# MoE gate/up weight streaming: loading two experts' weights in halves, with reworked semaphore counts

A Trainium2 kernel in raw Bass, reviewed for correctness before it was run.

## The reference

~~~python
import math
import jax, jax.numpy as jnp
from jax import lax
import numpy as np
D_MODEL = 1024
BATCH = 1
SEQ = 512
DEPTH = 2
N_MIXERS = 2
RMS_EPS = 1e-6
NEG_INF = -1e30
A_HEADS = 16
A_KV_HEADS = 4
A_HEAD_DIM = D_MODEL // A_HEADS
A_WINDOW = 128
A_BLOCK = 128
A_IN = (A_HEADS + 2 * A_KV_HEADS) * A_HEAD_DIM
B_HEADS = 8
B_HEAD_DIM = D_MODEL // B_HEADS
B_CONV = 4
B_CHUNK = 64
B_IN = 4 * D_MODEL + 4 * B_HEADS
N_GROUPS = 4
EXPERTS_PER_GROUP = 8
N_EXPERTS = N_GROUPS * EXPERTS_PER_GROUP
TOP_K = 2
D_EXPERT = D_MODEL // 4
kernel_name = "hybrid_swa_gdn_hmoe_encoder"
def rmsnorm(x, g):
    xf = x.astype(jnp.float32)
    y = xf * lax.rsqrt(jnp.mean(xf * xf, axis=-1, keepdims=True) + RMS_EPS) * g.astype(jnp.float32)
    return y.astype(x.dtype)
def l2norm(x):
    return x * lax.rsqrt(jnp.sum(x * x, axis=-1, keepdims=True) + RMS_EPS)
def alibi_slopes(n_heads):
    return np.array([2.0 ** (-8.0 * (h + 1) / n_heads) for h in range(n_heads)], np.float32)
def windowed_attention(h, w_in, q_gain, k_gain, sink, w_out):
    B, S, _ = h.shape
    H, G, dh, BLK = A_HEADS, A_KV_HEADS, A_HEAD_DIM, A_BLOCK
    R = H // G
    nb = S // BLK
    proj = h @ w_in
    q, k, v = jnp.split(proj, [H * dh, (H + G) * dh], axis=-1)
    q = rmsnorm(q.reshape(B, S, H, dh), q_gain)
    k = rmsnorm(k.reshape(B, S, G, dh), k_gain)
    v = v.reshape(B, S, G, dh)
    qb = q.reshape(B, nb, BLK, G, R, dh)
    pad = ((0, 0), (BLK, BLK), (0, 0), (0, 0))
    kp = jnp.pad(k, pad).reshape(B, nb + 2, BLK, G, dh)
    vp = jnp.pad(v, pad).reshape(B, nb + 2, BLK, G, dh)
    kw = jnp.concatenate([kp[:, :-2], kp[:, 1:-1], kp[:, 2:]], axis=2)
    vw = jnp.concatenate([vp[:, :-2], vp[:, 1:-1], vp[:, 2:]], axis=2)
    scores = jnp.einsum('bnqgrd,bnkgd->bngrqk', qb, kw,
                        preferred_element_type=jnp.float32) * (dh ** -0.5)
    qi = np.arange(BLK)
    kj = np.arange(3 * BLK)
    dist = np.abs(BLK + qi[:, None] - kj[None, :]).astype(np.float32)
    s_abs = (np.arange(nb)[:, None] - 1) * BLK + kj[None, :]
    mask = (dist <= A_WINDOW)[None] & ((s_abs >= 0) & (s_abs < S))[:, None, :]
    slopes = alibi_slopes(H).reshape(G, R)
    alibi = -slopes[:, :, None, None] * dist[None, None]
    scores = jnp.where(mask[None, :, None, None], scores + alibi[None, None], NEG_INF)
    sink_b = sink.astype(jnp.float32).reshape(1, 1, G, R, 1, 1)
    m = jnp.maximum(jnp.max(scores, axis=-1, keepdims=True), sink_b)
    p = jnp.exp(scores - m)
    attn = p / (jnp.sum(p, axis=-1, keepdims=True) + jnp.exp(sink_b - m))
    out = jnp.einsum('bngrqk,bnkgd->bnqgrd', attn.astype(vw.dtype), vw)
    return out.reshape(B, S, H * dh) @ w_out
def short_conv(u, w):
    K, C = w.shape
    return lax.conv_general_dilated(u, w[:, None, :].astype(u.dtype), window_strides=(1,),
                                    padding=[(K // 2, K - 1 - K // 2)],
                                    dimension_numbers=('NWC', 'WIO', 'NWC'),
                                    feature_group_count=C)
def gated_delta_chunked(q, k, v, g, beta):
    B, H, S, dk = q.shape
    dv = v.shape[-1]
    C = B_CHUNK
    nc = S // C
    q = q * (dk ** -0.5)
    q, k, v = (t.reshape(B, H, nc, C, t.shape[-1]) for t in (q, k, v))
    g = g.reshape(B, H, nc, C)
    beta = beta.reshape(B, H, nc, C)
    gc = jnp.cumsum(g, axis=-1)
    tril = jnp.tril(jnp.ones((C, C), bool))
    strict = jnp.tril(jnp.ones((C, C), bool), -1)
    diff = gc[..., :, None] - gc[..., None, :]
    decay = jnp.where(tril, jnp.exp(jnp.where(tril, diff, 0.0)), 0.0)
    kb = k * beta[..., None]
    L = jnp.where(strict, jnp.einsum('bhnid,bhnjd->bhnij', kb, k) * decay, 0.0)
    a_mat = L + jnp.eye(C, dtype=L.dtype)
    rhs = jnp.concatenate([v * beta[..., None], kb * jnp.exp(gc)[..., None]], axis=-1)
    sol = lax.linalg.triangular_solve(a_mat, rhs, left_side=True, lower=True, unit_diagonal=True)
    u, w = sol[..., :dv], sol[..., dv:]
    intra = jnp.where(tril, jnp.einsum('bhnid,bhnjd->bhnij', q, k) * decay, 0.0)
    q_dec = q * jnp.exp(gc)[..., None]
    k_dec = k * jnp.exp(gc[..., -1:] - gc)[..., None]
    chunk_decay = jnp.exp(gc[..., -1])
    def step(state, xs):
        q_i, k_i, u_i, w_i, a_i, d_i = xs
        v_new = u_i - jnp.einsum('bhck,bhkv->bhcv', w_i, state)
        o_i = jnp.einsum('bhck,bhkv->bhcv', q_i, state) + jnp.einsum('bhcs,bhsv->bhcv', a_i, v_new)
        state = state * d_i[..., None, None] + jnp.einsum('bhck,bhcv->bhkv', k_i, v_new)
        return state, o_i
    xs = tuple(jnp.moveaxis(t, 2, 0) for t in (q_dec, k_dec, u, w, intra, chunk_decay))
    state0 = jnp.zeros((B, H, dk, dv), jnp.float32)
    _, o = lax.scan(step, state0, xs)
    return jnp.moveaxis(o, 0, 2).reshape(B, H, S, dv)
def gated_deltanet(h, w_in, conv_w, a_log, dt_bias, o_gain, w_out):
    B, S, D = h.shape
    H, dk = B_HEADS, B_HEAD_DIM
    proj = h @ w_in
    qkv, z, a, b = jnp.split(proj, [3 * D, 4 * D, 4 * D + 2 * H], axis=-1)
    qkv = jax.nn.silu(short_conv(qkv, conv_w))
    q, k, v = jnp.split(qkv, 3, axis=-1)
    def heads(t):
        return t.reshape(B, S, H, dk).transpose(0, 2, 1, 3).astype(jnp.float32)
    q, k, v = l2norm(heads(q)), l2norm(heads(k)), heads(v)
    a = a.astype(jnp.float32).reshape(B, S, 2, H).transpose(2, 0, 3, 1)
    b = b.astype(jnp.float32).reshape(B, S, 2, H).transpose(2, 0, 3, 1)
    A = jnp.exp(a_log.astype(jnp.float32))[:, None, :, None]
    g = -A * jax.nn.softplus(a + dt_bias.astype(jnp.float32)[:, None, :, None])
    beta = jax.nn.sigmoid(b)
    o_fwd = gated_delta_chunked(q, k, v, g[0], beta[0])
    def flip(t):
        return jnp.flip(t, axis=2)
    o_bwd = flip(gated_delta_chunked(flip(q), flip(k), flip(v), flip(g[1]), flip(beta[1])))
    o = (o_fwd + o_bwd).transpose(0, 2, 1, 3)
    o = rmsnorm(o, o_gain) * jax.nn.silu(z.reshape(B, S, H, dk).astype(jnp.float32))
    return o.reshape(B, S, D).astype(h.dtype) @ w_out
def hierarchical_moe(h, w_group, b_group, w_expert, b_expert, w_gate, w_up, w_down):
    B, S, D = h.shape
    t = h.reshape(B * S, D)
    g_logits = (t @ w_group).astype(jnp.float32) + b_group.astype(jnp.float32)
    g_prob, g_idx = lax.top_k(jax.nn.softmax(g_logits, axis=-1), 1)
    e_logits = ((t @ w_expert).astype(jnp.float32) + b_expert.astype(jnp.float32)
                ).reshape(-1, N_GROUPS, EXPERTS_PER_GROUP)
    e_sel = jnp.take_along_axis(e_logits, g_idx[:, :, None], axis=1)[:, 0]
    e_prob, e_idx = lax.top_k(jax.nn.softmax(e_sel, axis=-1), TOP_K)
    gate = g_prob * e_prob / jnp.sum(e_prob, axis=-1, keepdims=True)
    expert_id = g_idx * EXPERTS_PER_GROUP + e_idx
    combine = jnp.sum(jax.nn.one_hot(expert_id, N_EXPERTS, dtype=jnp.float32) * gate[..., None], axis=1)
    hid = jax.nn.silu(jnp.einsum('td,edf->tef', t, w_gate)) * jnp.einsum('td,edf->tef', t, w_up)
    hid = hid * combine[..., None].astype(hid.dtype)
    return jnp.einsum('tef,efd->td', hid, w_down).reshape(B, S, D)
def setup_inputs(seed: int = 0) -> dict:
    key = jax.random.key(seed)
    ks = jax.random.split(key, 24)
    n_a = (DEPTH + 1) // 2
    n_b = DEPTH // 2
    f32 = jnp.float32
    def nrm(k, shape, fan_in):
        return jax.random.normal(k, shape, f32) * fan_in ** -0.5
    def gain(k, shape):
        return 1.0 + 0.02 * jax.random.normal(k, shape, f32)
    dt = jnp.exp(jax.random.uniform(ks[12], (n_b, 2, B_HEADS), f32, math.log(1e-3), math.log(1e-1)))
    return {
        "x": jax.random.normal(ks[0], (BATCH, SEQ, D_MODEL), f32),
        "norm_mix": gain(ks[1], (DEPTH, D_MODEL)),
        "norm_ffn": gain(ks[2], (DEPTH, D_MODEL)),
        "attn_w_in": nrm(ks[3], (n_a, D_MODEL, A_IN), D_MODEL),
        "attn_q_gain": gain(ks[4], (n_a, A_HEAD_DIM)),
        "attn_k_gain": gain(ks[5], (n_a, A_HEAD_DIM)),
        "attn_sink": 0.5 * jax.random.normal(ks[6], (n_a, A_HEADS), f32),
        "attn_w_out": nrm(ks[7], (n_a, A_HEADS * A_HEAD_DIM, D_MODEL), A_HEADS * A_HEAD_DIM),
        "gdn_w_in": nrm(ks[8], (n_b, D_MODEL, B_IN), D_MODEL),
        "gdn_conv": nrm(ks[9], (n_b, B_CONV, 3 * D_MODEL), B_CONV),
        "gdn_a_log": jnp.log(jax.random.uniform(ks[10], (n_b, 2, B_HEADS), f32, 1.0, 16.0)),
        "gdn_dt_bias": dt + jnp.log(-jnp.expm1(-dt)),
        "gdn_o_gain": gain(ks[11], (n_b, B_HEAD_DIM)),
        "gdn_w_out": nrm(ks[13], (n_b, D_MODEL, D_MODEL), D_MODEL),
        "moe_w_group": nrm(ks[14], (DEPTH, D_MODEL, N_GROUPS), D_MODEL),
        "moe_b_group": 0.01 * jax.random.normal(ks[15], (DEPTH, N_GROUPS), f32),
        "moe_w_expert": nrm(ks[16], (DEPTH, D_MODEL, N_EXPERTS), D_MODEL),
        "moe_b_expert": 0.01 * jax.random.normal(ks[17], (DEPTH, N_EXPERTS), f32),
        "moe_w_gate": nrm(ks[18], (DEPTH, N_EXPERTS, D_MODEL, D_EXPERT), D_MODEL),
        "moe_w_up": nrm(ks[19], (DEPTH, N_EXPERTS, D_MODEL, D_EXPERT), D_MODEL),
        "moe_w_down": nrm(ks[20], (DEPTH, N_EXPERTS, D_EXPERT, D_MODEL), D_EXPERT),
    }
def reference(x, norm_mix, norm_ffn, attn_w_in, attn_q_gain, attn_k_gain, attn_sink, attn_w_out,
              gdn_w_in, gdn_conv, gdn_a_log, gdn_dt_bias, gdn_o_gain, gdn_w_out,
              moe_w_group, moe_b_group, moe_w_expert, moe_b_expert, moe_w_gate, moe_w_up, moe_w_down):
    for i in range(DEPTH):
        h = rmsnorm(x, norm_mix[i])
        j = i // N_MIXERS
        if i % N_MIXERS == 0:
            x = x + windowed_attention(h, attn_w_in[j], attn_q_gain[j], attn_k_gain[j],
                                       attn_sink[j], attn_w_out[j])
        else:
            x = x + gated_deltanet(h, gdn_w_in[j], gdn_conv[j], gdn_a_log[j], gdn_dt_bias[j],
                                   gdn_o_gain[j], gdn_w_out[j])
        h = rmsnorm(x, norm_ffn[i])
        x = x + hierarchical_moe(h, moe_w_group[i], moe_b_group[i], moe_w_expert[i], moe_b_expert[i],
                                 moe_w_gate[i], moe_w_up[i], moe_w_down[i])
    return x
_drawn_inputs = setup_inputs
def setup_inputs(seed=0):
    import zlib
    import numpy as np
    out = dict(_drawn_inputs(seed))
    spreads = {}
    factors = {'attn_k_gain': 2.669, 'gdn_o_gain': 2.962, 'moe_b_group': 2.872, 'attn_sink': 3.303}
    for name, (base, spread) in spreads.items():
        noise = np.random.default_rng([zlib.crc32(name.encode()), seed]).standard_normal(out[name].shape)
        drawn = base * np.exp(spread * noise) if base else spread * noise
        out[name] = __import__('jax').numpy.asarray(drawn.astype(out[name].dtype))
    for name, factor in factors.items():
        out[name] = (out[name] * factor).astype(out[name].dtype)
    return out
~~~

## The kernel before

This version passed the check below.

Parts that the change does not touch are left out, as marked.

~~~python
import numpy as np
import concourse.bass as bass
from concourse import mybir
from concourse.alu_op_type import AluOpType as ALU
from contextlib import ExitStack
F32 = mybir.dt.float32
F32R = mybir.dt.float32r
I32 = mybir.dt.int32
ACT = mybir.ActivationFunctionType
AX = mybir.AxisListType.X
P = 128
D = 1024
SEQ = 512
TT = SEQ // P
KC = D // P
EPS = 1e-6
PANEL = 512
A_HEADS, A_KV, A_DH = 16, 4, 64
A_IN = (A_HEADS + 2 * A_KV) * A_DH
BAND = 3 * P
SCORES = 12
FAR = 1e32
B_HEADS, B_DK = 8, 128
B_IN = 4 * D + 4 * B_HEADS
GROUPS, PER_GROUP = 4, 8
EXPERTS = GROUPS * PER_GROUP
F = D // 4
FC = F // P
SLOTS = 64
HALF = D // 2
PASSES = -(-SEQ // SLOTS)
ROWS = PASSES * SLOTS
NOBODY = 60000
RING = 3
AHEAD = 4
EARLY = 2
SLOT = (2 * KC * F) + FC * D
REPEL = -1e30
def build(nc, ap, out):
    ctx = ExitStack()
    with ctx:
        def sb(name, shape, dt=F32):
            return ctx.enter_context(nc.sbuf_tensor(name, shape, dt))
        def sem(name):
            return ctx.enter_context(nc.semaphore(name))
        def dram(name, shape):
            return nc.dram_tensor(name, shape, F32, kind="Internal").ap()
# ... lines 48 to 51 left out
        SHARED = (("ht", [P, KC, SEQ]), ("gain", [P, 2, D]), ("ring", [P, RING, SLOT]), ("arena", [P, 18432]))
        with ExitStack() as scope:
            ht, gain, ring, arena = [scope.enter_context(nc.sbuf_tensor(n, shape, F32)) for n, shape in SHARED]
# ... lines 55 to 64 left out
        bank = [ctx.enter_context(nc.psum_tensor(f"bank{i}", [P, PANEL], F32)) for i in range(8)]
        def cut(at, *shape):
            size = int(np.prod(shape))
            view = arena[:, at:at + size]
            if len(shape) == 2:
                view = view.rearrange("p (a b) -> p a b", a=shape[0])
# ... lines 71 to 83 left out
        GU_SLOTS, DN_SLOTS = 7, 8
        gu_full = [sem(f"gu_full{i}") for i in range(GU_SLOTS)]
        dn_full = [sem(f"dn_full{i}") for i in range(DN_SLOTS)]
        panel_full = [sem(f"panel_full{i}") for i in range(2)]
        PANELS_A = 5
        PAIR = 2 * KC * PANEL
        flat_ring = [v[:, :, :].rearrange("p r n -> p (r n)") for v in (ring, ring_r)]
        Q_AT = 17408 - 4096
        gain2 = arena[:, 17408:18432]
        SPLIT = (0, 1, 3, 4)
# ... lines 94 to 96 left out
        def ht_high(k, half):
            if k != 3:
                at = (Q_AT - 2048, Q_AT + 2048)[half] if k == 0 else 4096 + half * 2048
                part = arena_r[:, at:at + 2048]
            elif half:
                part = gain_r[:, :, :].rearrange("p a n -> p (a n)")
            else:
                part = flat_ring[True][:, 2 * PAIR:]
            return part.rearrange("p (c n) -> p c n", c=4)
        def ht_parts(k, c, cols):
            return (ht_high(k, c // 4)[:, c % 4, cols], ht_r[:, c, cols])
# ... lines 108 to 114 left out
        GB = PANELS_A
        PANELS = list(range(GB + 10))
        LOW_BY = {n: "pool" if GB < n < GB + 7 else "dve" for n in PANELS}
        def low_count(n):
            return 4 * sum(1 for m in PANELS if m < n and LOW_BY[m] == LOW_BY[n])
        def split_high(act, n, quarters=range(4)):
            for q in quarters:
# ... lines 122 to 149 left out
        def split_done(pe, n, c):
            if c % 2 == 0:
                pe.wait_ge(panel_low[LOW_BY[n]], low_count(n) + c // 2 + 1)
        GU = 2 * KC * F
        ARENA_SLOT = 8960
        DN = FC * D
        in_ring = lambda at, size: flat_ring[False][:, at:at + size]
        gu_home = [arena[:, ARENA_SLOT:ARENA_SLOT + GU], in_ring(PAIR, GU), in_ring(PAIR + GU, GU), in_ring(0, GU),
                   ht[:, :, :].rearrange("p c n -> p (c n)"), hn[:, :, :].rearrange("p t n -> p (t n)"),
                   x[:, :, :].rearrange("p t n -> p (t n)")]
        X_HOME, GAIN2_HOME = 6, 7
        spare = sb("spare", [P, DN])
        dn_home = [arena[:, ARENA_SLOT + GU:ARENA_SLOT + SLOT], in_ring(2 * PAIR, DN), spare[:, :],
                   arena[:, 2 * D:2 * D + DN], in_ring(GU, DN), in_ring(GU + DN, DN),
                   gain[:, :, :].rearrange("p w n -> p (w n)"), arena[:, 18432 - DN:18432]]
        GU_LATE, DN_LATE = 3, 2
        GU_OF = [e % GU_SLOTS for e in range(EXPERTS - 4)] + [0, 3, 4, 5]
        DN_OF = [e % DN_SLOTS for e in range(EXPERTS - 1)] + [0]
        def gate_up(slot):
            return gu_home[slot].rearrange("p (w c m) -> p w c m", w=2, c=KC)
        def down(slot):
            return dn_home[slot].rearrange("p (m n) -> p m n", m=FC)
        def nth_use(of, l, e):
            return l * of.count(of[e]) + of[:e].count(of[e]) + 1
        def user_before(of, e):
            return max((k for k in range(e) if of[k] == of[e]), default=None)
        const_in = sem("const_in")
        CONSTS_IN, GDN_CONSTS_IN = 16 * 13, 16 * 25
        x_in = [sem(f"rows_in{t}") for t in range(TT)]
        gain_in = [sem("gain_mix_in"), sem("gain_ffn_in")]
        consts = sem("consts")
        ln = {n: sem(f"norm_{n}") for n in ("squared", "mean", "root", "rows")}
        tp = {n: sem(f"turn_{n}") for n in ("turned", "act", "dve")}
        TPN = [0, 2, 3, 5]
        chain = {e: sem(f"{e}_chain") for e in ("dve", "act", "pool")}
        table_in = [sem(f"table_in{l}") for l in range(2)]
        class Order:
            def __init__(self, eng, s):
                self.eng, self.s, self.n, self.base = eng, s, 0, 0
            def mark(self, ins):
                ins.then_inc(self.s, 1)
                self.n += 1
                return self.base + self.n
            def wait(self, value):
                self.eng.wait_ge(self.s, value)
            def step(self, ins):
                self.wait(self.mark(ins))
        def square_rows(act, t):
            act.activation(hn[:, t, :], x[:, t, :], ACT.Square,
# ... lines 199 to 341 left out
        a = {n: sem("a_" + n) for n in (
            "proj", "proj_free", "squares", "sums", "roots", "unit", "qk_turned", "qk_copied",
            "scores", "biased", "bias", "negmax", "weights", "sink_less", "sink_w", "w_turned", "w_act", "w_dve",
            "values", "heads")}
        IN_ORDER = [2, 0, 1]
        UNITS_A, PAIRS_A = TT * A_HEADS, A_HEADS // 2
# ... lines 348 to 361 left out
        def attention_pe(pe):
# ... lines 363 to 387 left out
            for k in range(UNITS_A // 2 + 6):
# ... lines 389 to 410 left out
                for u in (2 * k - 10, 2 * k - 9):
                    if 0 <= u < UNITS_A:
                        hp, head, keys = pair_of(u), head_of(u), blocks(block_of(u))
                        pe.wait_ge(a["w_dve" if u % 2 else "w_act"], u // 2 + 1)
                        if u % 8 == 0 and hp >= 2:
                            pe.wait_ge(a["heads"], hp - 1)
                        for j, kb in enumerate(keys):
                            last = pe.matmul(bank[5 + hp % 2][:, u % 8 * A_DH:(u % 8 + 1) * A_DH],
# ... lines 419 to 486 left out
        def attention_dve(dve, o):
            o.step(dve.scalar_tensor_tensor(out=dist, in0=dist, scalar=-1.0, in1=dist, op0=ALU.mult, op1=ALU.max))
            unit = 0
            def finish(hp):
# ... lines 491 to 496 left out
                dve.tensor_tensor(hn[:, :, hp * P:(hp + 1) * P].rearrange("p n (e d) -> p n e d", e=2),
                                  bank[5 + hp % 2][:, :].rearrange("p (n e d) -> p n e d", n=TT, e=2),
                                  by_block(row_sum[:, 2, g]).unsqueeze(3).to_broadcast([P, TT, 2, A_DH]),
                                  ALU.mult).then_inc(a["heads"], 1)
            def squares(i, t):
                    j, u = IN_ORDER[i], 4 * i + t
                    heads = 4 if j == 2 else 8
                    dve.wait_ge(a["squares"], u + 1)
                    o.wait(o.mark(dve.tensor_reduce(head_ss[:, u, 0, 0:heads],
                                      square[:, u % 2, 0:heads * A_DH].rearrange("p (h d) -> p h d", d=A_DH),
                                      AX, ALU.add)))
# ... lines 508 to 588 left out
        def attention_pool(pool):
            def root(u):
                heads = 4 if u < 4 else 8
                pool.wait_ge(a["sums"], u + 1)
                pool.tensor_tensor(head_ss[:, u, 2, 0:heads], head_ss[:, u, 1, 0:heads], mhalf[:, 0:heads],
                                   ALU.pow).then_inc(a["roots"], 1)
            for u in range(8):
# ... lines 596 to 603 left out
        DIRS, LEVELS = 2, 7
        TOP, HB = LEVELS - 1, P // 2
        SIDES = (slice(0, HB), slice(HB, P))
        MASKS = 7
        MASKS_AT = 15360
# ... lines 609 to 622 left out
        move = sb("move", [P, LEVELS])
        mask_bits, masks_made = consts, a["heads"]
        def incl_of(d):
            return incl[:, d, :]
# ... lines 627 to 667 left out
        at_xgt = ml.at
        xgt = ml.take(RING, KC * SLOTS)
        gated = ml.take(F // 2)
        at_hidden = ml.at
        hidden = ml.take(RING, F // 2)
        hidden_t = ml.take(RING, 2 * SLOTS)
        at_y = ml.at
        y_out = ml.take(RING, HALF)
        y_in = [cut(2 * D * t, 2, D) for t in range(TT)]
        ml.at = 2 * D * TT
# ... lines 678 to 692 left out
        assert ml.at <= ARENA_SLOT and ARENA_SLOT + SLOT <= MASKS_AT
        at_slot = cut(at_xgt, 2, TT, P)
        entries = cut(at_y, 2, TT, 2 * EXPERTS)
        picks = [cut(at_y + (1 + k) * HALF, TT, EARLY * SLOTS) for k in range(2)]
        key = cut(at_hidden, TT, EXPERTS)
        oh_sum = cut(at_hidden + TT * EXPERTS, TT, EXPERTS)
        masked = cut(at_hidden + 2 * TT * EXPERTS, 2, TT, EXPERTS)
        nobody = sb("nobody", [P, EXPERTS * ROWS * 2 // P])
        pos_i = sb("pos_i", [P, 2, TT], I32)
        idx_i = sb("idx_i", [P, 2, EXPERTS], I32)
        idx_st = sb("idx_st", [P, 1, 2], I32)
        most_i = sb("most_i", [P, 1], I32)
        late_dma = [sem(f"late_dma{l}") for l in range(2)]
        late_weights = [sem(f"late_weights{l}") for l in range(2)]
        late_step = [sem(f"late_step{l}") for l in range(2)]
        PER = dict(most=1, stored=16 * TT, routed=TT, logits=TT, pool_c=1, dve=2, exp_g=1, exp_e=1, onehots=1,
                   ranks=1, pos=1, placed=2 * TT, lists=1, idx=1, combined=TT)
        PER.update({n: EXPERTS for n in ("st", "turned", "xgt", "up", "silu", "hidden", "hid_turned", "hid_t",
                                         "y_sum", "y_copied")})
        s = {n: sem("moe_" + n) for n in PER}
        xg_full = [sem(f"xg_full{i}") for i in range(AHEAD)]
        y_stored = [sem(f"y_stored{i}") for i in range(RING)]
        y_back = x_in
        y_sent = x_in + gu_full[0:TT]
        Y_SENT = [16 + 32] * TT + [2 * 32 * GU_OF.count(i) for i in range(TT)]
        pick = dict(made=a["bias"], rows=a["sink_less"], kept=a["sink_w"])
        PICK = dict(made=A_HEADS, rows=PAIRS_A, kept=PAIRS_A)
        def slot_uses(l, s):
            return sum(1 for e in range(EXPERTS) if e % RING == s) * l
        def rows_in(l, e):
            made = e % AHEAD < EARLY
            return 16 * ((EXPERTS // AHEAD - made) * l + e // AHEAD + 1 - made)
        def moe_constants(pool, l, o):
            pool.iota(revs, [[-1, EXPERTS]], base=64, channel_multiplier=0,
                      allow_small_or_imprecise_dtypes=True)
            pool.iota(base, [[ROWS, EXPERTS]], base=0, channel_multiplier=0,
                      allow_small_or_imprecise_dtypes=True)
            for k in range(2):
                pool.iota(payload[:, :, 2 * k], [[P, TT]], base=0, channel_multiplier=1,
                          allow_small_or_imprecise_dtypes=True)
                pool.iota(payload[:, :, 2 * k + 1], [[2 * P, TT]], base=2 * k * SEQ, channel_multiplier=2,
                          allow_small_or_imprecise_dtypes=True)
                pool.iota(listed[:, k, 0, :], [[P, TT]], base=-NOBODY, channel_multiplier=1,
                          allow_small_or_imprecise_dtypes=True)
                pool.iota(listed[:, k, 1, :], [[2 * P, TT]], base=2 * k * SEQ - NOBODY, channel_multiplier=2,
                          allow_small_or_imprecise_dtypes=True)
            pool.iota(slot_no.rearrange("p (h j) -> p h j", h=2), [[0, 2], [1, SLOTS]], base=0, channel_multiplier=0,
                      allow_small_or_imprecise_dtypes=True)
            pool.memset(first_of[:, 0:1], float(NOBODY))
            o.step(pool.memset(first_of[:, 1:2], float(NOBODY + 1)))
            pool.affine_select(out=first_of[:, 1:2], in_=first_of[:, 1:2], compare_op=ALU.is_ge, fill=float(NOBODY),
                               base=-SLOTS, pattern=[[0, 1]], channel_multiplier=1)
            if l == 0:
                pool.wait_ge(masks_made, PAIRS_A + 1)
            else:
                pool.wait_ge(g["ready"], TT)
# ... lines 749 to 754 left out
        def moe_pool(pool, l, o):
# ... lines 756 to 769 left out
            def scatter(e):
                pool.wait_ge(s["y_copied"], e + 1 + l * PER["y_copied"])
                pool.indirect_dma_start(
                    out=y_rows[l], out_offset=bass.IndirectOffsetOnAxis(ap=idx_i[:, 1, e:e + 1], axis=0),
                    in_=y_out[:, e % RING, :], in_offset=None,
                    bounds_check=4 * SEQ - 1, oob_is_err=False).then_inc(y_stored[e % RING], 16)
            for e in range(EARLY, AHEAD):
                gather(e)
# ... lines 778 to 813 left out
        LATE_DMA, LATE_WEIGHTS, LATE_STEPS, LATE = 16 * 4, 16 * 3, 11, EXPERTS * (PASSES - 1)
        STEP = dict(indices=2, turned=3, copied=4, gate_up=5, silu=6, hidden=7, hid_turned=8, hid_t=9, y=10,
                    y_copied=11)
        def late_passes(eng, l, ready, one_pass):
            eng.wait_ge(s["most"], 1 + l)
            most = eng.value_load(most_i[0:1, 0:1], min_val=0, max_val=SEQ)
            with eng.If(most > SLOTS):
                eng.wait_ge(s["y_copied"], EXPERTS * (l + 1))
                for i in range(RING):
                    eng.wait_ge(y_stored[i], 16 * slot_uses(l + 1, i))
                if ready:
# ... lines 825 to 844 left out
        def moe_pe(pe, l):
            for _ in range(6):
                pe.matmul(bank[3][:, 0:KC * (GROUPS + EXPERTS)], ones[:, :], router[:, l].rearrange("p c n -> p (c n)"),
                          start=True, stop=True)
            pe.wait_ge(s["onehots"], 1 + l * PER["onehots"])
            pe.matmul(bank[1][:, 0:TT * EXPERTS], upper[:, :], oh_sum.rearrange("p t e -> p (t e)"),
                      start=True, stop=False)
            for k in range(TT - 1):
                pe.matmul(bank[1][:, (k + 1) * EXPERTS:TT * EXPERTS].rearrange("p (t e) -> p t e", e=EXPERTS),
                          ones[:, :], oh_sum[:, k:k + 1, :].to_broadcast([P, TT - 1 - k, EXPERTS]),
                          start=False, stop=k == TT - 2)
            for k in range(TT):
                last = pe.matmul(bank[1][:, TT * EXPERTS:(TT + 1) * EXPERTS], ones[:, :], oh_sum[:, k, :],
                                 start=k == 0, stop=k == TT - 1)
            last.then_inc(s["ranks"], 1)
            for n in range(2 * TT):
                pe.wait_ge(s["placed"], n + 1 + l * PER["placed"])
                last = pe.matmul(bank[2][:, 0:2 * EXPERTS], at_slot[:, n // TT, n % TT, :],
                                 entries[:, n // TT, n % TT, :], start=n == 0, stop=n == 2 * TT - 1)
            last.then_inc(s["lists"], 1)
            def turn_rows(e):
                at = slice(SLOTS * (e % 2), SLOTS * (e % 2 + 1))
                for c in range(KC):
                    last = pe.transpose(bank[0][:, c * SLOTS:(c + 1) * SLOTS],
                                        rows_of(e)[:, c::KC], ident[at, at])
                return last
            def gate_and_up(i, slot):
                w = gate_up(slot)
                for c in range(KC):
                    for m in range(FC):
                        last = pe.matmul(bank[1][m * SLOTS:(m + 1) * SLOTS, 0:2 * P].rearrange("p (w n) -> p w n", w=2),
                                         xgt[:, i, c * SLOTS:(c + 1) * SLOTS], w[:, :, c, m::FC],
                                         start=c == 0, stop=c == KC - 1)
                return last
            def down_rows(i, slot):
                d = down(slot)
                for m in range(FC):
                    for half in range(2):
                        last = pe.matmul(bank[3][half * SLOTS:(half + 1) * SLOTS, :],
                                         hidden_t[:, i, m * SLOTS:(m + 1) * SLOTS],
                                         d[:, m, half * HALF:(half + 1) * HALF],
                                         start=m == 0, stop=m == FC - 1)
                return last
            def pick_rows():
                pe.wait_ge(pick["made"], PICK["made"] + 1 + l)
                for t in range(TT):
                    for half in range(2):
                        last = pe.matmul(pick_bank(half)[:, :], picks[0][:, t, :], hn[:, t, half * HALF:(half + 1) * HALF],
                                         start=t == 0, stop=t == TT - 1)
                last.then_inc(pick["rows"], 1)
            def turn(e):
                if e < EARLY:
                    pe.wait_ge(pick["kept"], PICK["kept"] + 2 * (l + 1))
                else:
                    pe.wait_ge(xg_full[e % AHEAD], rows_in(l, e))
                if e:
                    pe.wait_ge(s["xgt"], e + l * PER["xgt"])
                turn_rows(e).then_inc(s["turned"], 1)
            def project_down(e):
                slot = DN_OF[e]
                pe.wait_ge(dn_full[slot], 16 * nth_use(DN_OF, l, e))
                pe.wait_ge(s["hid_t"], e + 1 + l * PER["hid_t"])
                if e:
                    pe.wait_ge(s["y_copied"], e + l * PER["y_copied"])
                down_rows(e % RING, slot).then_inc(s["y_sum"], 1)
            def body(e):
                slot = GU_OF[e]
                pe.wait_ge(gu_full[slot], 32 * nth_use(GU_OF, l, e))
                pe.wait_ge(s["xgt"], e + 1 + l * PER["xgt"])
                gate_and_up(e % RING, slot).then_inc(s["up"], 1)
                if e < EXPERTS - 1:
                    turn(e + 1)
                if e:
                    project_down(e - 1)
                pe.wait_ge(s["hidden"], e + 1 + l * PER["hidden"])
                if e:
                    pe.wait_ge(s["hid_t"], e + l * PER["hid_t"])
                pe.transpose(bank[2][:, 0:P], hidden[:, e % RING, :], ident[:, :]).then_inc(s["hid_turned"], 1)
            def late(e, j, after):
                after(dma=3)
                turn_rows(0).then_inc(late_step[l], 1)
                after("copied")
                after(weights=True)
                gate_and_up(0, GU_LATE).then_inc(late_step[l], 1)
                after("hidden")
                pe.transpose(bank[2][:, 0:P], hidden[:, 0, :], ident[:, :]).then_inc(late_step[l], 1)
                after("hid_t")
                down_rows(0, DN_LATE).then_inc(late_step[l], 1)
            pick_rows()
            turn(0)
            for e in range(EXPERTS):
                body(e)
            project_down(EXPERTS - 1)
            late_passes(pe, l, None, late)
        def moe_act(act, l):
# ... lines 940 to 947 left out
            def take(e):
                act.wait_ge(s["turned"], e + 1 + l * PER["turned"])
                act.copy(xgt[:, e % RING, :], bank[0][:, :]).then_inc(s["xgt"], 1)
            take(0)
            for e in range(EXPERTS):
                act.wait_ge(s["up"], e + 1 + l * PER["up"])
                if e or l:
                    act.wait_ge(s["hidden"], e + l * PER["hidden"])
# ... lines 956 to 964 left out
        def moe_dve(dve, l, o):
            lg = logits[:, :, 0:GROUPS]
            def bc(v, n):
                return v.unsqueeze(2).to_broadcast([P, TT, n])
            def first_max(src, n, col, dst):
                o.step(dve.tensor_reduce(stat[:, col, :], src, AX, ALU.max))
                kk = key[:, :, 0:n]
                o.step(dve.tensor_tensor(kk, src, bc(stat[:, col, :], n), ALU.is_equal))
                o.step(dve.tensor_tensor(kk, kk, revs[:, 0:n].unsqueeze(1).to_broadcast([P, TT, n]), ALU.mult))
                o.step(dve.tensor_reduce(stat[:, 15, :], kk, AX, ALU.max))
# ... lines 975 to 1038 left out
            def take_y(e):
                dve.wait_ge(s["y_sum"], e + 1 + l * PER["y_sum"])
                if e >= RING or l:
                    dve.wait_ge(y_stored[e % RING], 16 * (slot_uses(l, e % RING) + e // RING))
                dve.tensor_copy(y_out[:, e % RING, :], bank[3][:, :]).then_inc(s["y_copied"], 1)
            for e in range(EXPERTS):
                dve.wait_ge(s["silu"], e + 1 + l * PER["silu"])
                dve.tensor_tensor(hidden[:, e % RING, :], gated, bank[1][:, P:2 * P], ALU.mult
                                  ).then_inc(s["hidden"], 1)
                if e:
                    take_y(e - 1)
                dve.wait_ge(s["hid_turned"], e + 1 + l * PER["hid_turned"])
                dve.tensor_copy(hidden_t[:, e % RING, :], bank[2][:, 0:P]).then_inc(s["hid_t"], 1)
            take_y(EXPERTS - 1)
            def late(e, j, after):
# ... lines 1054 to 1075 left out
        def finish_dve(dve, o):
            dve.wait_ge(x_again, 16 * TT * 2)
            for k in range(2):
                for t in range(TT):
                    dve.wait_ge(y_sent[TT * k + t], Y_SENT[TT * k + t] + 16)
                    for c in (slice(0, D),) if (k, t) != (1, TT - 1) else (slice(0, HALF), slice(HALF, D)):
                        last = dve.scalar_tensor_tensor(out=x[:, t, c], in0=y_in[t][:, k, c],
# ... lines 1083 to 1088 left out
        def send_out(sp):
            for i in range(RING):
                sp.wait_ge(y_stored[i], 16 * slot_uses(2, i))
            for k in range(2):
# ... lines 1093 to 1096 left out
            for t in range(TT):
                halves = (slice(0, D),) if t < TT - 1 else (slice(0, HALF), slice(HALF, D))
                for i, c in enumerate(halves):
                    sp.wait_ge(s["combined"], TT + t + 1 + i)
                    sp.dma_start(out[0, t * P:(t + 1) * P, c], x[:, t, c]).then_inc(const_in, 16)
            sp.wait_ge(const_in, GDN_CONSTS_IN + 16 * (TT + 1))
        def read_back(sp, l):
            for i in range(RING):
                sp.wait_ge(y_stored[i], 16 * slot_uses(l + 1, i))
            for t in range(TT):
# ... lines 1107 to 1112 left out
        HH, HALVES = 4, B_HEADS // 4
        CONV = 4
        CHANNELS = 3 * D // P
# ... lines 1116 to 1127 left out
        s_buf, st_buf = [[gl.take(HH, P) for _ in range(2)] for _ in range(2)]
        def sides_of(v, part=0):
            return flat_view(v)[:, part * HH * HB:(part + 1) * HH * HB].rearrange("p (h n) -> p h n", h=HH)
        w_low, top_sum = [[sides_of(v, part) for v in w_buf] for part in range(2)]
# ... lines 1132 to 1169 left out
        NB = DIRS * B_HEADS
# ... lines 1171 to 1178 left out
        TAPS, OSQ, OSS, ORS = 12, 12, 12, 12
        def chunk(t, d):
            return t if d == 0 else TT - 1 - t
        PAIRED = ((0, TT - 1), (1, TT - 2))
# ... lines 1183 to 1224 left out
        UNITS = list(units())
        QUARTERS = [(), (0, 1), (2, 3), ()]
# ... lines 1227 to 1316 left out
        def to_tokens_pe(pe, unit):
            U = unit[0]
# ... lines 1319 to 1338 left out
        def four(pe, b, lhs, rhs):
            for h in range(HH):
                last = pe.matmul(bank[b][:, h * P:(h + 1) * P], lhs(h), rhs(h), start=True, stop=True)
            return last
        def turn_four(pe, b, src):
            for h in range(HH):
                last = pe.transpose(bank[b][:, h * P:(h + 1) * P], src[:, h, :], ident[:, :])
# ... lines 1346 to 1358 left out
        def by_side(pe, b, lhs, rhs, across=False):
# ... lines 1360 to 1364 left out
            return last
        def turn_sides(pe, b, src):
            for h in range(HH):
                for side in SIDES:
# ... lines 1369 to 1454 left out
        def gdn_act(act):
            for hf in range(HALVES):
                for unit in UNITS[12 * hf:12 * hf + 12]:
                    U = unit[0]
# ... lines 1459 to 1608 left out
        def gdn_pool(pool, o):
# ... lines 1610 to 1623 left out
            for t in range(TT):
                pool.wait_ge(g["oss"], OSS + t + 1)
                pool.tensor_tensor(o_ss[:, 2, t, :], o_ss[:, 1, t, :], mhalf[:, 0:B_HEADS], ALU.pow
                                   ).then_inc(g["ors"], 1)
        def triangle(pool, dst, src, d):
            return pool.affine_select(out=dst, in_=src, compare_op=ALU.is_ge, fill=0.0, base=0,
                                      pattern=[[0, HH], [1 if d == 0 else -1, P]],
# ... lines 1631 to 1729 left out
        def gdn_dve(dve, o):
# ... lines 1731 to 1733 left out
            for hf in range(HALVES):
                for unit in UNITS[12 * hf:12 * hf + 12]:
                    U = unit[0]
# ... lines 1737 to 1788 left out
        def tokens_dve(dve, o, unit):
            U, hf, w, h, V = unit
            src = bank[4 + U % 2][:, :].rearrange("p (t n) -> p t n", t=TT)
            if V is None:
                dve.wait_ge(g["ta"], U + 1)
                dve.tensor_copy(v_tok2[:, h], src).then_inc(g["tok"], 1)
                return
            dve.wait_ge(g["sq"], V + 1)
# ... lines 1797 to 1799 left out
            if w == 0 and V % 8 >= 2:
                dve.wait_ge(g["tc"], V - 1)
            dve.tensor_tensor(k_tok[:, h] if w else q_tok[:, U % 2], src,
                              qk_ss[:, 1, V, :].unsqueeze(2).to_broadcast([P, TT, P]), ALU.mult
                              ).then_inc(g["tok"], 1)
# ... lines 1805 to 1821 left out
        def inverse_dve(dve, o, p):
# ... lines 1823 to 1837 left out
            for l in range(1, LEVELS):
# ... lines 1839 to 1867 left out
                else:
                    for slot in range(2):
                        dve.wait_ge(g["un"], at_level(p, l, slot))
                        for i, side in enumerate(SIDES):
                            last = dve.tensor_copy(s_buf[slot][side, :, SIDES[1 - i]],
                                                   sides_in(bank[3 * slot + 1])[side, :, :])
# ... lines 1874 to 1901 left out
                        for h in range(HH):
                            o_ = slice(h * P, (h + 1) * P)
                            last = dve.scalar_tensor_tensor(out=state[:, d, o_], in0=state[:, d, o_],
                                                            scalar=one("dl", c, hf, d, h), in1=bank[4 * d + 3][:, o_],
                                                            op0=ALU.mult, op1=ALU.add)
                    last.then_inc(g["s"], 1)
            for d in range(DIRS):
                dst = hn[:, chunk(n, d), hf * PANEL:(hf + 1) * PANEL]
                dve.wait_ge(g["av"], 8 * hf + 2 * n + d + 1)
                if n == 0:
                    dve.tensor_copy(dst, bank[4 * d][:, :]).then_inc(g["o2"], 1)
                    continue
                if n == 1:
                    dve.wait_ge(g["qc"], 6 * hf + d + 1)
                else:
                    dve.wait_ge(g["qa"], 4 * hf + 2 * (n - 2) + d + 1)
                dve.tensor_tensor(dst, dst, bank[4 * d][:, :], ALU.add).then_inc(g["o2"], 1)
        block = ctx.enter_context(nc.Block())
        def load_panel(sp, n, src, freed=None):
            if freed:
                sp.wait_ge(*freed)
            sp.dma_start(panel(n), src).then_inc(panel_full[n % 2], 16)
        def load_gate_up(sp, l, e, freed):
            slot, before = GU_OF[e], user_before(GU_OF, e)
            for f in (freed if before is None else [(s["up"], before + 1 + l * PER["up"])]):
                sp.wait_ge(*f)
            part = "e (p c) f -> e p (c f)"
            for at, name in ((0, "moe_w_gate"), (KC * F, "moe_w_up")):
                src = ap[name][l].rearrange(part, c=KC)[e]
                sp.dma_start(gu_home[slot][:, at:at + KC * F], src).then_inc(gu_full[slot], 16)
        def load_down(sp, l, e, freed):
            slot, before = DN_OF[e], user_before(DN_OF, e)
            for f in (freed if before is None else [(s["y_sum"], before + 1 + l * PER["y_sum"])]):
                sp.wait_ge(*f)
            sp.dma_start(down(slot), ap["moe_w_down"][l].rearrange("e (p c) n -> e p c n", c=FC)[e]
                         ).then_inc(dn_full[slot], 16)
        def moe_first(sp, l):
            freed = [[(a["heads"], PAIRS_A)], [(g["o2"], 16)]][l]
            load_gate_up(sp, l, 0, freed)
            load_down(sp, l, 0, freed)
        def moe_sync(sp, l):
            b = 2 * TT * l
            kept_rows = [(s["stored"], 16 * TT * (l + 1)), (pick["rows"], PICK["rows"] + 1 + l)]
            half_way, done = [(back, b + TT)], [(back, b + 2 * TT)]
            x_spilled = [(x_kept, 16 * TT * (l + 1)), (ln["rows"], TT * (2 * l + 2))]
            gu_freed = [None, half_way, half_way, done, [(s["routed"], TT * (l + 1))], kept_rows, x_spilled]
            ring_end = [[(a["heads"], PAIRS_A)], [(g["zp"], 8)]][l]
            dn_freed = [None, ring_end, [(const_in, CONSTS_IN)], [(s["pool_c"], l + 1)], done, done,
                        [(ln["rows"], TT * (2 * l + 2))], [[(a["heads"], PAIRS_A)], [(g["ready"], TT)]][l]]
            for k in (1, 2, GAIN2_HOME):
                load_down(sp, l, k, dn_freed[k])
            for e in (1, 2):
                load_gate_up(sp, l, e, gu_freed[e])
            load_down(sp, l, 3, dn_freed[3])
            for t in range(TT):
# ... lines 1957 to 1961 left out
            for e in (4, X_HOME, 5):
                load_gate_up(sp, l, e, gu_freed[e])
            for e in range(GU_SLOTS, EXPERTS):
                load_gate_up(sp, l, e, None)
                if e >= DN_SLOTS:
                    load_down(sp, l, e, None)
            if l == 0:
                sp.wait_ge(s["y_sum"], max(e for e in range(EXPERTS) if DN_OF[e] == GAIN2_HOME) + 1)
                sp.dma_start(gain2, ap["norm_mix"][1:2, :].to_broadcast([P, D])).then_inc(gain_in[0], 16)
            sp.wait_ge(s["up"], EXPERTS * l + max(e for e in range(EXPERTS) if GU_OF[e] == X_HOME) + 1)
            for t in range(TT):
                sp.dma_start(x[:, t, :], x_rows[l][t * P:(t + 1) * P, :]).then_inc(x_again, 16)
            def late(e, j, after):
                after()
                part = "e (p c) f -> e p (c f)"
                for at, name in ((0, "moe_w_gate"), (KC * F, "moe_w_up")):
                    src = ap[name][l].rearrange(part, c=KC)[bass.ds(e, 1)].squeeze(0)
                    sp.dma_start(gu_home[GU_LATE][:, at:at + KC * F], src).then_inc(late_weights[l], 16)
                src = ap["moe_w_down"][l].rearrange("e (p c) n -> e p c n", c=FC)[bass.ds(e, 1)].squeeze(0)
                sp.dma_start(down(DN_LATE), src).then_inc(late_weights[l], 16)
            late_passes(sp, l, None, late)
        def load_constants(sp):
            sp.dma_start(gain[:, 1, :], ap["norm_ffn"][0:1, :].to_broadcast([P, D])).then_inc(gain_in[1], 16)
            sp.dma_start(sink, ap["attn_sink"].to_broadcast([P, A_HEADS])).then_inc(const_in, 16)
            for w, name in enumerate(("attn_q_gain", "attn_k_gain")):
                for two in range(2):
                    sp.dma_start(qk_gain[two * A_DH:(two + 1) * A_DH, w:w + 1],
# ... lines 1989 to 1997 left out
        def _(sp):
            for t in range(TT):
                sp.dma_start(x[:, t, :], ap["x"][0, t * P:(t + 1) * P, :]).then_inc(x_in[t], 16)
            for i, j in enumerate(IN_ORDER):
                load_panel(sp, i, rows(ap["attn_w_in"][0])[:, :, j * PANEL:(j + 1) * PANEL],
                           (a["proj"], 4) if i == 2 else None)
# ... lines 2004 to 2013 left out
            w_in, w_out = rows(ap["gdn_w_in"][0]), rows(ap["gdn_w_out"][0])
            used = [(s["up"], 27), (s["y_sum"], 32)] + [(g["proj"], 4), (g["proj"], 8), (g["av"], 8), (g["proj"], 16)]
            for i in range(6):
                at = (i % 3) * D + (i // 3) * PANEL
# ... lines 2018 to 2031 left out
        def _(pool):
# ... lines 2033 to 2051 left out
            attention_pool(pool)
            pool.wait_ge(a["heads"], PAIRS_A)
            masks_pool(pool, o)
            moe_constants(pool, 0, o)
# ... lines 2056 to 2062 left out
        def _(act):
# ... lines 2064 to 2074 left out
            attention_act(act)
            act.wait_ge(a["heads"], PAIRS_A)
            for t in range(TT):
                turn_act(act, 1, t)
# ... lines 2079 to 2094 left out
        def _(pe):
# ... lines 2096 to 2099 left out
            attention_pe(pe)
            pe.wait_ge(a["heads"], PAIRS_A)
            for t in range(TT):
                turn_pe(pe, 1, t)
# ... lines 2104 to 2166 left out
_OUT = ((1, SEQ, D), "float32")
def kernel(**inputs):
# ... lines 2169 to 2172 left out
    for name, value in inputs.items():
        value = np.ascontiguousarray(value)
        arrays["in_" + name] = value
        aps[name] = nc.dram_tensor("in_" + name, value.shape, mybir.dt.from_np(value.dtype),
                                   kind="ExternalInput").ap()
    out = nc.dram_tensor("out_0", _OUT[0], F32, kind="ExternalOutput").ap()
# ... lines 2179 to 2182 left out
~~~

## The change

The change shortens two waits in the MoE weight stream by moving the gate and up weights of two experts in halves. Expert 7 is the first to reuse slot 0, and its first half is to load as soon as expert 0's matmuls have consumed the first four K-chunks, announced by a new `half_up` signal. The last expert's weights arrive as two halves on two semaphores, so its first four chunks can be multiplied while the rest is still landing. `GU_INC`, `GU_SUM` and `gu_loaded` restate the semaphore counts for both layers.

~~~diff
--- before.py
+++ after.py
@@ -170,8 +170,15 @@
         def down(slot):
             return dn_home[slot].rearrange("p (m n) -> p m n", m=FC)
         def nth_use(of, l, e):
             return l * of.count(of[e]) + of[:e].count(of[e]) + 1
+        FIRST_AGAIN, LAST = GU_SLOTS, EXPERTS - 1
+        LAST_SIGNAL = 1
+        GU_INC = [64 if e == FIRST_AGAIN else 32 for e in range(EXPERTS)]
+        GU_SUM = [sum(n for e, n in enumerate(GU_INC) if GU_OF[e] == i) + (32 if i == LAST_SIGNAL else 0)
+                  for i in range(GU_SLOTS)]
+        def gu_loaded(l, e):
+            return l * GU_SUM[GU_OF[e]] + sum(GU_INC[k] for k in range(e + 1) if GU_OF[k] == GU_OF[e])
         def user_before(of, e):
             return max((k for k in range(e) if of[k] == of[e]), default=None)
         const_in = sem("const_in")
         CONSTS_IN, GDN_CONSTS_IN = 16 * 13, 16 * 25
@@ -713,10 +720,11 @@
         xg_full = [sem(f"xg_full{i}") for i in range(AHEAD)]
         y_stored = [sem(f"y_stored{i}") for i in range(RING)]
         y_back = x_in
         y_sent = x_in + gu_full[0:TT]
-        Y_SENT = [16 + 32] * TT + [2 * 32 * GU_OF.count(i) for i in range(TT)]
+        Y_SENT = [16 + 32] * TT + [2 * GU_SUM[i] for i in range(TT)]
         pick = dict(made=a["bias"], rows=a["sink_less"], kept=a["sink_w"])
+        half_up, HALF_UP = a["heads"], PAIRS_A
         PICK = dict(made=A_HEADS, rows=PAIRS_A, kept=PAIRS_A)
         def slot_uses(l, s):
             return sum(1 for e in range(EXPERTS) if e % RING == s) * l
         def rows_in(l, e):
@@ -867,15 +875,19 @@
                 for c in range(KC):
                     last = pe.transpose(bank[0][:, c * SLOTS:(c + 1) * SLOTS],
                                         rows_of(e)[:, c::KC], ident[at, at])
                 return last
-            def gate_and_up(i, slot):
+            def gate_and_up(i, slot, e=None):
                 w = gate_up(slot)
                 for c in range(KC):
+                    if e == LAST and c == KC // 2:
+                        pe.wait_ge(gu_full[LAST_SIGNAL], (l + 1) * GU_SUM[LAST_SIGNAL])
                     for m in range(FC):
                         last = pe.matmul(bank[1][m * SLOTS:(m + 1) * SLOTS, 0:2 * P].rearrange("p (w n) -> p w n", w=2),
                                          xgt[:, i, c * SLOTS:(c + 1) * SLOTS], w[:, :, c, m::FC],
                                          start=c == 0, stop=c == KC - 1)
+                    if e == 0 and c == KC // 2 - 1:
+                        last.then_inc(half_up, 1)
                 return last
             def down_rows(i, slot):
                 d = down(slot)
                 for m in range(FC):
@@ -908,11 +920,11 @@
                     pe.wait_ge(s["y_copied"], e + l * PER["y_copied"])
                 down_rows(e % RING, slot).then_inc(s["y_sum"], 1)
             def body(e):
                 slot = GU_OF[e]
-                pe.wait_ge(gu_full[slot], 32 * nth_use(GU_OF, l, e))
+                pe.wait_ge(gu_full[slot], gu_loaded(l, e))
                 pe.wait_ge(s["xgt"], e + 1 + l * PER["xgt"])
-                gate_and_up(e % RING, slot).then_inc(s["up"], 1)
+                gate_and_up(e % RING, slot, e).then_inc(s["up"], 1)
                 if e < EXPERTS - 1:
                     turn(e + 1)
                 if e:
                     project_down(e - 1)
@@ -1922,14 +1934,30 @@
                 sp.wait_ge(*freed)
             sp.dma_start(panel(n), src).then_inc(panel_full[n % 2], 16)
         def load_gate_up(sp, l, e, freed):
             slot, before = GU_OF[e], user_before(GU_OF, e)
+            if e in (FIRST_AGAIN, LAST):
+                load_by_halves(sp, l, e, slot, before)
+                return
             for f in (freed if before is None else [(s["up"], before + 1 + l * PER["up"])]):
                 sp.wait_ge(*f)
             part = "e (p c) f -> e p (c f)"
             for at, name in ((0, "moe_w_gate"), (KC * F, "moe_w_up")):
                 src = ap[name][l].rearrange(part, c=KC)[e]
                 sp.dma_start(gu_home[slot][:, at:at + KC * F], src).then_inc(gu_full[slot], 16)
+        def load_by_halves(sp, l, e, slot, before):
+            part = "e (p c) f -> e p (c f)"
+            size = KC * F // 2
+            for half in range(2):
+                if e == FIRST_AGAIN and half == 0:
+                    sp.wait_ge(half_up, HALF_UP + 1 + l)
+                else:
+                    sp.wait_ge(s["up"], before + 1 + l * PER["up"])
+                full = gu_full[LAST_SIGNAL if e == LAST and half else slot]
+                for at, name in ((0, "moe_w_gate"), (KC * F, "moe_w_up")):
+                    src = ap[name][l].rearrange(part, c=KC)[e]
+                    sp.dma_start(gu_home[slot][:, at + half * size:at + (half + 1) * size],
+                                 src[:, half * size:(half + 1) * size]).then_inc(full, 16)
         def load_down(sp, l, e, freed):
             slot, before = DN_OF[e], user_before(DN_OF, e)
             for f in (freed if before is None else [(s["y_sum"], before + 1 + l * PER["y_sum"])]):
                 sp.wait_ge(*f)
~~~

## The check

The check is the build for the chip, then a run in the instruction-level simulator with its race detector on. The run must end, and the outputs must be finite and agree with the reference within bounds. The ways it can end:

A. it passes
B. a data race: two accesses to the same memory (SBUF, PSUM or DRAM) that nothing orders, a PSUM bank conflict among them
C. a semaphore race: a wait that different increments can meet, or an increment or clear that is not ordered with a wait and can change what the wait sees
D. deadlock or hang: instructions wait on each other for ever, whether the build finds the cycle, the simulator stops, or the run times out
E. NaN or inf turns up in an output or on the way
F. wrong values: finite, but they differ from the reference by more than the check allows
G. a read of memory that was never written or still holds another tile's data, or an access out of bounds
H. the build refuses the kernel: no space, an operand or instruction that the hardware rules do not allow, or a check of the builder such as low-precision accumulation
I. the chip stops the program with an error

## The review, before the run

**Counts of `gu_full`.** `GU_OF` gives slot 0 experts 0, 7, 14, 21, 28. It gives slot 1 experts 1, 8, 15, 22, and slot 5 experts 5, 12, 19, 26, 31.
- Expert 7 sends four DMAs, so it adds 64, and slot 0 sums to 192 per layer. `gu_loaded(0, 7)` is 96, which is right.
- Slot 1 sums to 128 + 32 = 160. `(l + 1) * GU_SUM[LAST_SIGNAL]` is 160, then 320, which is right.
- Slot 5 gets 32 from expert 31's first half, for a total of 160.
- `Y_SENT` uses `2 * GU_SUM[i]`, which matches.

**Last expert.** Both halves wait for `s["up"] >= 27 + 32*l`. By then PE has passed expert 22's wait on `gu_full[1]`, so borrowing that semaphore is ordered. PE waits before chunk 4, which is where the second half starts. Safe.

**Layout.** `gate_up` views the slot as `(w c m)`, so chunks 0–3 are the first 1024 columns of each matrix. `size = KC * F // 2` is 1024, and the source slice matches. Safe.

**Late passes.** These call `gate_and_up(0, GU_LATE)` with `e=None`, so no extra wait or increment is taken. Safe.

**`half_up`, the place that deserves the least trust.** It is `a["heads"]` with `HALF_UP = PAIRS_A`, that is 8. SP waits for `HALF_UP + 1 + l`: 9 in layer 0 and 10 in layer 1.

That base assumes the semaphore rests at 8 after attention. However, the kernel already has `mask_bits, masks_made = consts, a["heads"]`, and `moe_constants` does `pool.wait_ge(masks_made, PAIRS_A + 1)` in layer 0. The old version passed, so mask building must supply a ninth increment. It comes before the MoE constants are finished, hence before any expert matmul.

The counts are therefore 8 from attention, at least 9 after the masks, and PE's layer-0 half signal is the tenth or later. SP's layer-0 wait for 9 is met by the masks. SP's layer-1 wait for 10 is met at the latest by layer 0's signal. Neither wait is tied to the matmuls it should guard. A base of at least `PAIRS_A + 1` was needed.

**Whether another wait on SP closes the gap.** Before expert 7, SP issues experts 4, 6 and 5. The nearest gate is `kept_rows`, which needs `pick["rows"]`. PE raises that in `pick_rows()`, before `turn(0)` and `body(0)`. So SP may start expert 7's first half while PE has not begun `gate_and_up(0, 0)`.

The DMA writes `gu_home[0]`, columns 0–1023 and 2048–3071. PE reads the same bytes through `w[:, :, c, m::FC]` for c = 0..3. Nothing orders the two. Only the second half keeps the sound wait `s["up"] >= before + 1`.

The layer-0 write is also unordered against expert 0's own load, as far as waits on `gu_full[0]` go: no engine SP has synchronised with has waited for `gu_full[0] >= 32` by then. The Trainium skill's "DMA: Bandwidth & Descriptors" says that sharing an engine or queue does not order two DMAs.

**Second symptom.** Expert 7's first half adds 32 increments to the same semaphore that PE's wait for 32 in `body(0)` counts. That would be a semaphore race if they could meet the wait in place of expert 0's own. The overlapping memory write should be seen first.

**Values.** The race may or may not corrupt expert 0, depending on how deep the DMA backlog is. The race detector does not need corruption to stop the run.

**Deadlock.** All waits are at or below reachable counts, and the faulty wait is too easy rather than too strict. No cycle was found.

**Build.** The change adds no tensor or semaphore, and the slices are aligned and contiguous.

**Numerics.** Matmul order and start/stop flags are unchanged.

Chances: A 0.04, B 0.67, C 0.20, D 0.02, E 0.01, F 0.03, G 0.01, H 0.01, I 0.01.

Forecast: B.

## The result

The version failed with a data race.

~~~text
RaceCondition: Single-core race (core 0)
READ(arena) without proper synchronization with prior op WRITE(arena) that updates gu_full0 to 48, but this READ only waited on gu_full0 >= 32. The prior op is SDMA packets on HWDGE queue of SP (qSPDynamicHW) engines 0,1,2,3,4,5,6,7,8,9,10,11,12,13,14,15 (#61 on engine 0).
Prior Instruction I-139 :  SP DMACopy wait:S[a_heads]>=9 out=[dt.float32@arena_set+8960:[[18432, 128], [1, 1024]]] in=[dt.float32@in_moe_w_gate_set+1835008:[[2048, 128], [1, 1024]]] queue=qSPDynamicHW mode=Copy oob_is_err=True cce_op=AluOpType.bypass single_packet=False ant_dge_precooked=True  update:S[gu_full0]+=16
Current Instruction I-4940 :  PE Matmult wait:S[moe_xgt]>=1 out=[dt.float32@bank1_set:[[512, 64], [1, 256]]] in=[dt.float32@arena_set+8960:[[18432, 128], [2048, 2], [2, 128]], dt.float32@arena_set+4096:[[18432, 128], [1, 64]]] start_tensor_calc=True stop_tensor_calc=False tile_size=(128, 64) tile_position=(0, 0) 
~~~

## The repair

A later version passed the same check. Against the failing version:

~~~diff
--- before.py
+++ after.py
@@ -717,19 +717,19 @@
         PER.update({n: EXPERTS for n in ("st", "turned", "xgt", "up", "silu", "hidden", "hid_turned", "hid_t",
                                          "y_sum", "y_copied")})
         s = {n: sem("moe_" + n) for n in PER}
         xg_full = [sem(f"xg_full{i}") for i in range(AHEAD)]
         y_stored = [sem(f"y_stored{i}") for i in range(RING)]
         y_back = x_in
         y_sent = x_in + gu_full[0:TT]
         Y_SENT = [16 + 32] * TT + [2 * GU_SUM[i] for i in range(TT)]
         pick = dict(made=a["bias"], rows=a["sink_less"], kept=a["sink_w"])
-        half_up, HALF_UP = a["heads"], PAIRS_A
+        half_up, HALF_UP = a["scores"], UNITS_A
         PICK = dict(made=A_HEADS, rows=PAIRS_A, kept=PAIRS_A)
         def slot_uses(l, s):
             return sum(1 for e in range(EXPERTS) if e % RING == s) * l
         def rows_in(l, e):
             made = e % AHEAD < EARLY
             return 16 * ((EXPERTS // AHEAD - made) * l + e // AHEAD + 1 - made)
         def moe_constants(pool, l, o):
             pool.iota(revs, [[-1, EXPERTS]], base=64, channel_multiplier=0,
                       allow_small_or_imprecise_dtypes=True)
~~~

## Why

**The fault.** Two lines together cause it: `half_up, HALF_UP = a["heads"], PAIRS_A` and, in `load_by_halves`, `sp.wait_ge(half_up, HALF_UP + 1 + l)`. The base `PAIRS_A` is 8, so in layer 0 SP waits for `a["heads"] >= 9`. That is only right if the semaphore rests at 8 when PE signals.

It does not rest there. The unchanged code makes `masks_made` a second name for `a["heads"]` in `mask_bits, masks_made = consts, a["heads"]`. It also has `pool.wait_ge(masks_made, PAIRS_A + 1)` in `moe_constants` for layer 0. A ninth increment therefore comes from elsewhere, by its name from mask building (its line is left out above), before any expert matmul, and it satisfies SP's wait. PE's own `last.then_inc(half_up, 1)` arrives later and guards nothing in layer 0.

**The message.** I-139 waits on `S[a_heads]>=9` and reads `moe_w_gate` at offset 1835008. One expert holds 1024 × 256 = 262144 elements and 7 × 262144 = 1835008, so this is expert 7, layer 0. The output, 1024 columns from `arena` + 8960, is the first half of the gate matrix in slot 0.

Expert 0's two DMAs bring `gu_full0` to 32, and expert 7's first brings it to 48. I-4940 waits for `moe_xgt` >= 1, reads `arena` + 8960 and has `start_tensor_calc=True`. It is the matmul with c = 0 and m = 0 of `gate_and_up` in `body(0)`. PE had waited only for 32, so the write that makes 48 is unordered with this read.

**The repair.** The whole change is one line: `half_up, HALF_UP = a["scores"], UNITS_A`. `UNITS_A` is 4 × 16 = 64, so SP now waits for 65 in layer 0 and 66 in layer 1.

The increment lines for `a["scores"]` are left out above. The passing run fits a resting value of 64 with no other later increment. On that reading only PE's signal can make 65, and only its second signal can make 66.

The signal sits on the last matmul of chunk 3 of expert 0. Matmuls complete in program order, so all reads of the first four chunks are over by then. PE also waited for `gu_full[0]` at 32 before those matmuls, so expert 0's load is ordered before the overwrite as well. The repair cures the ordering; it does not merely quiet the checker.

`GU_INC`, `GU_SUM`, `gu_loaded`, `Y_SENT` and the last expert's two-semaphore load are unchanged by the repair and had no part in the failure.

**Not settled.** The tool names the DMA as the prior operation, but the run stopped there. It does not show whether any value came out wrong, nor whether layer 1 would have failed separately. Its wait for 10 would already be met by layer 0's signal on top of the nine from attention and the masks. Keeping `a["heads"]` with a base of `PAIRS_A + 1` looks workable if nothing else increments it; not run.

## On a chip

Yes, it could do harm: the first halves of expert 7's gate and up weights may land in slot 0 before PE has read expert 0's first four chunks, which gives finite but wrong results that depend on timing. This rests on the code, where nothing else in the printed lines holds the DMA back for those matmuls, and on the Trainium skill's "DMA: Bandwidth & Descriptors", which leaves the ordering of a DMA to semaphore waits.

## The review in hindsight

The forecast was right. The deciding step was to treat the reused semaphore's resting value as something to be proved. The review found `masks_made` as an alias of `a["heads"]`, used the wait for `PAIRS_A + 1` to infer a ninth increment, and concluded that SP's wait for 9 was already met. It then checked that the nearest other gate, `pick["rows"]`, is raised before `body(0)`. The tool's addresses lie within the predicted columns and chunks.

One statement was not borne out by the run: "The layer-0 write is also unordered against expert 0's own load". It spoke for every engine SP had synchronised with, although several SP lines are left out. The tool reported the write against PE's read, not the two writes, so that extra conflict did not show. The clearance of the last expert's borrowed semaphore held: the repair left that code alone and the version passed.

## What to carry to other kernels

When a finished semaphore is borrowed for a new signal, search for every alias of it and count all increments up to the moment of the new one. The wait's threshold must be reachable only through the new signal, in every layer or trip. A base that is too low does not make the wait hang: it can let the wait pass early, so the wait looks right and may guard nothing. When an early refill is allowed, also check whether any other wait of the issuing engine would still hold it back.
